# A change to a kernel

A Trainium2 kernel in raw Bass. Each change is traced through the code before it is run; then its result is given, and at the end why.

## The inputs

From the reference program:

~~~python
D_MODEL = 1024
BATCH = 1
SEQ = 256
DEPTH = 2
CHUNK = 64
N_A = DEPTH // 2
N_B = DEPTH - N_A
EPS = 1e-6
POOL_WINDOWS = (2, 4, 8, 16)
N_POOL = len(POOL_WINDOWS)
POOL_GD = D_MODEL // N_POOL
N_HEADS = 8
QK_NOPE = 128
QK_ROPE = 64
V_DIM = 128
Q_RANK = 384
KV_RANK = 256
ROPE_THETA = 10000.0
ATTN_SCALE = 1.0 / math.sqrt(QK_NOPE + QK_ROPE)
Q_BLOCK = 128
N_GROUPS = 4
EXPERTS_PER_GROUP = 8
N_EXPERTS = N_GROUPS * EXPERTS_PER_GROUP
TOP_K = 2
D_EXPERT = 512
ROW_BLOCK = 256
RMS_EPS = 1e-6
D_FF = 2816
DA_HEADS = 4
DA_HEAD_DIM = 64
DA_V_DIM = 2 * DA_HEAD_DIM
DA_WIDTH = DA_HEADS * DA_V_DIM
ML_HEADS = 4
ML_QK_DIM = 64
ML_V_DIM = 128
ML_WIDTH = ML_HEADS * ML_V_DIM
ML_CONV = 4
ML_QK_COLS = 2 * ML_HEADS * ML_QK_DIM
MIX_WIDTH = DA_WIDTH + ML_WIDTH
COLS = (DA_HEADS * 2 * DA_HEAD_DIM, DA_HEADS * 2 * DA_HEAD_DIM, DA_WIDTH,
        ML_QK_COLS, ML_WIDTH, ML_WIDTH, 2 * ML_HEADS)
SPLIT_IDX = tuple(int(s) for s in np.cumsum(COLS)[:-1])
def setup_inputs(seed=0):
    out = dict(first_inputs(seed))
    for name, value in second_inputs(seed + 1).items():
        if name != "x":
            out[name + "_2"] = value
    return out
def setup_inputs(seed=0):
    import zlib
    import numpy as np
    out = dict(_drawn_inputs(seed))
    spreads = {}
    factors = {'kv_norm': 5.195, 'q_norm': 8.0, 'router_group_b': 5.728, 'ml_conv_b_2': 7.256}
    for name, (base, spread) in spreads.items():
        noise = np.random.default_rng([zlib.crc32(name.encode()), seed]).standard_normal(out[name].shape)
        drawn = base * np.exp(spread * noise) if base else spread * noise
        out[name] = __import__('jax').numpy.asarray(drawn.astype(out[name].dtype))
    for name, factor in factors.items():
        out[name] = (out[name] * factor).astype(out[name].dtype)
    return out
~~~

## The kernel

This version passes the check below. Parts that the changes do not touch are left out, as marked.

~~~python
import math
from contextlib import ExitStack
import numpy as np
import concourse.bass as bass
from concourse import mybir
F32 = mybir.dt.float32
F32R = mybir.dt.float32r
U32 = mybir.dt.uint32
ALU = mybir.AluOpType
ACT = mybir.ActivationFunctionType
AX = mybir.AxisListType
EPS = 1e-6
NS = 6
SLOT = 4096
C = 32
CAP = 32
NEG = -1e30
BIG = 65536.0
# ... lines 19 to 36 left out
ROWS = {}
# ... lines 38 to 43 left out
NROWS = _o
PLAN = ["pool", "moe0", "mla", "moe1", "fin", "ffn00", "mix0", "ffn01", "ffn10", "mix1", "ffn11"]
class Eng:
    def __init__(self, sem):
        self.sem, self.n, self.ops, self.seen = sem, 0, [], {}
    def wait(self, *toks):
        for t in toks:
# ... lines 51 to 56 left out
            if v > 0 and self.seen.get(sem.name, 0) < v:
                self.seen[sem.name] = v
                self.ops.append(lambda e, sem=sem, v=v: e.wait_ge(sem, v))
    def __call__(self, fn, *toks, sig=True):
        self.wait(*toks)
        if sig:
            self.n += 1
            self.ops.append(lambda e: fn(e).then_inc(self.sem, 1))
# ... lines 65 to 67 left out
    def last(self):
        return (self.sem, self.n)
# ... lines 70 to 72 left out
def build(nc, W, plan):
    ctx = ExitStack()
    with ctx:
        top = [(nc.sbuf_base + 63) // 64 * 64]
        def sb(name, shape, dt=F32, at=None):
            size = int(np.prod(shape[1:])) * 4
            off = top[0] if at is None else at
            if at is None:
                place[name] = off
                top[0] = (off + size + 31) // 32 * 32
            return nc.alloc_sbuf_tensor_at(name, shape, dt, offset=off)
        place = {}
        def sem(name):
            return ctx.enter_context(nc.semaphore(name))
        RING = sb("RING", [128, NS, SLOT])
        X = sb("X", [128, 2, 1024])
        XS = sb("XS", [128, 2, 1024])
        HT = sb("HT", [128, 8, 256])
        CS = sb("CS", [128, NCST])
        VE = sb("VE", [128, NVEC])
        RB = sb("RB", [128, 3, 1024])
        RR = sb("RR", [128, 72])
        JK = sb("JK", [128, 1024])
        SM = sb("SM", [128, 512])
        MH = sb("MH", [128, 16])
        WK = sb("WK", [128, 13440])
        IX = sb("IX", [128, 32], U32)
        FLAG = sb("FLAG", [128, 2], U32)
        WH = sb("WH", [128, 2, 2048], F32R, at=place["RING"] + 4 * SLOT * 4)
# ... lines 102 to 107 stand in the diff
        GWL = sb("GWL", [128, 64], F32R)
        PS = ctx.enter_context(nc.psum_tensor("PS", [128, 8, 512], F32))
        pe, act, dve, pool, sp = (Eng(sem(n)) for n in ("s_pe", "s_act", "s_dve", "s_pool", "s_sp"))
        slot_sem = [sem(f"s_slot{i}") for i in range(NS)]
        def cs(name, p=128):
            o, w = CST[name]
            return CS[0:p, o:o + w]
        def ve(name):
            o, w = VEC[name]
            return VE[:, o:o + w]
        loads, freed, slot_n, breaks = [], {}, [0] * NS, {}
        active, at_slot, prior, slot_user, cover = [list(range(NS))], [0], {}, {}, {}
        def take(*parts):
            i = len(loads)
            s = active[0][at_slot[0] % len(active[0])]
            at_slot[0] += 1
            prior[i] = [slot_user.get(s), cover.pop(s, None)]
            slot_user[s] = i
            view = RING[:, s, :]
            slot_n[s] += 16 * len(parts)
            loads.append((s, [(d(view), src) for d, src in parts]))
            return i, view, (slot_sem[s], slot_n[s])
# ... lines 130 to 150 stand in the diff
            if wanted:
                src, shape, tw, last = wanted.pop(0)()
                got = split(src, shape, tw)
                if last is not None:
                    give(last, got[2])
                issued.append(got)
        def next_split():
            if not issued:
                issue()
            issue()
            return issued.pop(0)
        def want_slabs(w, o, n, rows, cut, halves):
            box = {}
            def request(j):
                if j == 0:
                    box["t"] = take((lambda v: v[:, 0:rows * n].rearrange("p (c n) -> p c n", c=rows), w))
                i, v, tw = box["t"]
                v = v[:, 0:rows * n].rearrange("p (c n) -> p c n", c=rows)
                m = rows // halves if cut == "rows" else n // halves
                part = v[:, j * m:j * m + m, :] if cut == "rows" else v[:, :, j * m:j * m + m]
                return part, part.shape[1:], tw, i if j == halves - 1 else None
            return [lambda j=j: request(j) for j in range(halves)]
        def want_ffn(l, k):
# ... lines 174 to 176 left out
            for s in range(5):
                g = want_slabs(cols(512 * s, 512), 0, 512, 8, "cols", 2)
                u = want_slabs(cols(2816 + 512 * s, 512), 0, 512, 8, "cols", 2)
                wanted.extend([g[0], u[0], g[1], u[1]])
            box = {}
            def tail(j):
                if j == 0:
                    box["t"] = take((lambda v: v[:, 0:2048].rearrange("p (c n) -> p c n", c=8), cols(2560, 256)),
                                    (lambda v: v[:, 2048:4096].rearrange("p (c n) -> p c n", c=8), cols(5376, 256)))
                i, v, tw = box["t"]
                return v[:, 2048 * j:2048 * j + 2048].rearrange("p (c n) -> p c n", c=8), (8, 256), tw, i if j else None
            wanted.extend([lambda: tail(0), lambda: tail(1)])
            for s in range(6):
# ... lines 190 to 195 stand in the diff
                wanted.extend(want_slabs(win[:, o:o + 512].rearrange("(c p) n -> p c n", p=128), 0, 512, 8, cut, 2))
            for s in range(2):
                wanted.extend(want_slabs(W["mix_w_out"][l][512 * s:512 * s + 512, :].rearrange("(c p) n -> p c n", p=128),
                                         0, 1024, 4, "rows", 2))
        def mm3(out, lt, rt_, start, stop, *toks, sig=False):
            (lh, ll), (rh, rl) = lt, rt_
            mm(out, ll, rh, start, False, *toks)
            mm(out, lh, rl, False, False)
            return mm(out, lh, rh, False, stop, sig=sig)
        def dma_sem_load(name, dst, src, *toks):
            s = sem(name)
            act.wait(*toks)
            act.ops.append(lambda e: e.dma_start(dst, src).then_inc(s, 16))
            return (s, 16)
        def row(name, dst, *toks):
            o, w = ROWS[name]
            return dma_sem_load("d_" + name, dst, W["rows"][:, o:o + w].partition_broadcast(128)
                                if W["rows"].shape[0] != 1 else W["rows"][0:1, o:o + w].to_broadcast([128, w]), *toks)
        def barrier():
            for e in (pe, act, dve, pool):
                e.wait(*[o.last() for o in (pe, act, dve, pool)])
        def mm(out, lhsT, rhs, start, stop, *toks, sig=False):
            return pe(lambda e: e.matmul(out, lhsT, rhs, start=start, stop=stop), *toks, sig=sig)
        def tr(out, in_, p, *toks, sig=False):
            ident = CS[0:p, 0:p]
            return pe(lambda e: e.transpose(out, in_, ident), *toks, sig=sig)
        def ts(out, in0, s1, s2, o0, o1, *toks):
            if s2 is None:
                return dve(lambda e: e.tensor_scalar(out, in0, s1, None, o0), *toks)
            return dve(lambda e: e.tensor_scalar(out, in0, s1, s2, o0, o1), *toks)
        def tt(out, a, b, op, *toks):
            return dve(lambda e: e.tensor_tensor(out, a, b, op), *toks)
        def stt(out, a, s, b, o0, o1, *toks):
            return dve(lambda e: e.scalar_tensor_tensor(out, a, s, b, o0, o1), *toks)
        def av(out, in_, func, *toks, **kw):
            return act(lambda e: e.activation(out, in_, func, **kw), *toks)
        def cp(out, in_, *toks):
            return dve(lambda e: e.tensor_copy(out, in_), *toks)
        def rsq(out, ss, n, *toks):
            t = pool(lambda e: e.tensor_scalar(out, ss, 1.0 / n, EPS, ALU.mult, ALU.add), *toks)
            return pool(lambda e: e.tensor_tensor(out, out, MH[:, 0:out.shape[1]], ALU.pow), t)
        def first(name, dst, src):
            s = sem(name)
            sp.ops.append(lambda e: e.dma_start(dst, src).then_inc(s, 16))
            return (s, 16)
        xsrc = W["x"].rearrange("(b p) n -> p b n", p=128)
        xt = [first("d_x0", X[:, 0, :], xsrc[:, 0, :]), first("d_x1", X[:, 1, :], xsrc[:, 1, :])]
# ... lines 243 to 247 left out
        if plan[0] != "pool":
            act.wait(*t_rows.values())
        pool(lambda e: e.memset(MH[:, :], -0.5))
        pool.wait(pool.last())
        def norm_xs(*toks):
            ss, rs = SM[:, 0:2], SM[:, 2:4]
            sq, got = [], []
# ... lines 255 to 265 left out
        def transposed(outs, src, toks, banks=(0, 1, 2, 3), nch=8, free=None):
# ... lines 267 to 287 left out
        def transposed3(gain, src, toks, chunks=range(8), banks=(0, 1, 2, 3), hi_after=None, lo_after=None,
# ... lines 289 to 302 left out
            for c in chunks:
                bk, o = place_of[c]
                h = (act.sem, base + (c - c0) + 1)
                d = stt(HTL[:, c, :], PS[:, bk, o:o + 256], gain[:, c:c + 1], HTH[:, c, :].bitcast(F32), ALU.mult,
                        ALU.subtract, t, (act.sem, base + ((c - c0) | 1) + 1), lo_after)
                done[c] = [h, d]
            return done
        def ahead():
            if not issued:
                issue()
        def post_norm(banks, rowv, half, toks, tmp, after=None):
# ... lines 314 to 362 left out
        def stage_moe(l):
# ... lines 364 to 373 left out
            def al(n):
                w[0] += n
                return WK[:, w[0] - n:w[0]]
            S = al(2048).rearrange("p (b n) -> p b n", b=2)
# ... lines 378 to 380 left out
            HG = al(512).rearrange("p (k n) -> p k n", k=4)
            HE = al(256).rearrange("p (k n) -> p k n", k=2)
            Y = al(1024)
            L = al(72).rearrange("p (b n) -> p b n", b=2)
# ... lines 385 to 391 left out
            IE = al(4).rearrange("p (b n) -> p b n", b=2)
# ... lines 393 to 441 left out
            GO = SM[:, 128:192].rearrange("p (b n) -> p b n", b=2)
# ... lines 443 to 456 left out
            barrier()
# ... lines 458 to 541 left out
        def overflow(l, GO, flag, tflag):
# ... lines 543 to 551 left out
            GS = JK[:, 0:512].rearrange("p (f n) -> p f n", f=2)
            used, tsilu, thf, tadd, tdown = {}, {}, {}, {}, {}
            for n in range(64):
# ... lines 555 to 557 left out
                o["sp"].wait(used.get(n - 2))
# ... lines 559 to 602 left out
        def stage_fin():
            tx = norm_xs()
            for b in range(2):
                xt[b] = tt(X[:, b, :], XS[:, b, :], RB[:, 2, :], ALU.mult, tx[b], t_rows["final"])
        def stage_ffn(l, k):
            ring(4)
            rt = row(f"ng{l}{1 if k == 0 else 5}", RB[:, k, :], dve.last())
            tx = norm_xs(*x_after)
            ahead()
            th = transposed3(ve(f"ng{l}{0 if k == 0 else 4}"), lambda b, c: XS[:, b, c * 128:c * 128 + 128], tx,
                             free=ps_after)
            GS = WK[:, 11264:11776].rearrange("p (k n) -> p k n", k=2)
            VV = WK[:, 11776:12288].rearrange("p (k n) -> p k n", k=2)
            bank = {bk: ps_after for bk in range(8)}
            gs, hl = {}, {}
            for fp in range(11):
                for n in range(2):
                    hi, lo, tsp, key = next_split()
                    for fq in range(2):
# ... lines 622 to 627 left out
                        if n:
                            ta = av(GS[:, f % 2, :], PS[:, bk, 0:256], ACT.Silu, t, gs.get(f - 2))
                            gs[f] = bank[bk] = tv = tt(VV[:, f % 2, :], GS[:, f % 2, :], PS[:, bk, 256:512], ALU.mult,
                                                       t, ta)
                            ta = av(HFH[:, f, :], VV[:, f % 2, :], ACT.Copy, tv)
# ... lines 633 to 638 left out
        def down_proj(pairs, bank0, acts, ready, also, chunk):
            ah, al_ = acts
            units = []
            for fp in range(pairs):
# ... lines 643 to 648 left out
                for b in ((0, 1) if fp == pairs - 1 else (None,)):
                    for fp_, (hi, lo, tsp, key) in units:
                        for c in range(2):
                            f = chunk(2 * fp_ + c)
                            for bb in (range(2) if b is None else (b,)):
                                for h in range(2):
                                    t = mm3(PS[:, bank0 + 2 * bb + h, :],
                                            (ah[:, f, bb * 128:bb * 128 + 128], al_[:, f, bb * 128:bb * 128 + 128]),
                                            (hi[:, c, h * 512:h * 512 + 512], lo[:, c, h * 512:h * 512 + 512]),
                                            f == 0, f == 2 * pairs - 1, tsp, ready[f], also, sig=(h == 1))
                        sp_free[key] = t
                    if b == 0:
                        t0 = t
                units = []
            return [t0, t]
        def banks_pool(ids):
            return {"ids": list(ids), "at": 0, "tok": {i: None for i in ids}}
        def nb(bp):
            i = bp["ids"][bp["at"] % len(bp["ids"])]
# ... lines 668 to 861 stand in the diff
            lo, lw = ROWS[f"lam{l}"]
            w = [0]
            def al(n):
                w[0] += n
                assert w[0] <= 13440, w[0]
                return WK[:, w[0] - n:w[0]]
            DQ = al(1024).rearrange("p (h n) -> p h n", h=4)
            DK = al(1024).rearrange("p (h n) -> p h n", h=4)
            DV = al(1024).rearrange("p (b n) -> p b n", b=2)
            QK = al(4 * 260).rearrange("p (c n) -> p c n", c=4)
            CO = al(1024).rearrange("p (c n) -> p c n", c=4)
# ... lines 873 to 875 left out
            P = al(4 * 384).rearrange("p (k c n) -> p k c n", k=2, c=2)
# ... lines 877 to 879 left out
            UT = al(8).rearrange("p (b h) -> p b h", b=2)
            NT = al(8).rearrange("p (b h) -> p b h", b=2)
            LT = al(8)
            T1 = al(512)
            R2 = al(256)
            TQ = T1.rearrange("p (k n) -> p k n", k=2)
            YD = al(1024).rearrange("p (b n) -> p b n", b=2)
            YM = DQ.rearrange("p h n -> p (h n)").rearrange("p (b n) -> p b n", b=2)
            cos, sin = cs("cos"), cs("sin")
            lam_init = 0.8 - 0.6 * math.exp(-0.3 * l)
            tl = dma_sem_load(f"d_lam{l}", LR, W["rows"][0:1, lo:lo + lw].to_broadcast([128, lw]), dve.last())
            tx = norm_xs(*x_after)
            ahead()
            th = transposed3(ve(f"ng{l}2"), lambda b, c: XS[:, b, c * 128:c * 128 + 128], tx, free=ps_after)
# ... lines 894 to 900 left out
            bp = banks_pool(range(4, 8))
            bp["tok"] = {i: ps_after for i in bp["ids"]}
            bk = nb(bp)
            t1 = av(GWH[:, :], ve(f"gw{l}"), ACT.Copy)
            t2 = tt(GWL[:, :], ve(f"gw{l}"), GWH[:, :].bitcast(F32), ALU.subtract, t1)
# ... lines 906 to 918 left out
            ta = ts(GI[r4, :], PS[0:4, bk, 0:256], gb[r4, 0:1], None, ALU.add, None, t)
            tb = ts(GF[r4, :], PS[0:4, bk, 256:512], gb[r4, 1:2], None, ALU.add, None, t)
# ... lines 921 to 931 left out
            pend = []
            def rotate():
                if pend:
                    bk, dst, k, tq = pend.pop()
                    t = mm(PS[:, bk, 256:512], cs("swap"), TQ[:, k, :], True, True, tq, sig=True)
                    t3 = tt(dst, TQ[:, k, :], cos, ALU.mult, tq)
                    t4 = bp["tok"][bk] = tt(R2, PS[:, bk, 256:512], sin, ALU.mult, t, rot[0])
                    rot[0] = rot[k + 1] = tt(dst, dst, R2, ALU.add, t3, t4)
# ... lines 940 to 974 left out
            def scores(h):
                for d in range(2):
                    bk = d
                    for i in range(2):
                        o = PS[:, bk, 0:128] if i == 0 else PS[:, bk, 128:384]
                        t = mm(o, DQ[64 * d:64 * d + 64, h, i * 128:i * 128 + 128],
                               DK[64 * d:64 * d + 64, h, 0:128 + 128 * i], True, True, bt[bk], qk_done, sig=True)
                    p = P[:, h % 2, d, :]
                    bt[bk] = t = stt(p, PS[:, bk, 0:384], 0.125, mask, ALU.mult, ALU.add, t, pu.get(h - 2))
                    q = 4 * (h % 2) + 2 * d
                    m, s = SM[:, 32 + q:34 + q], SM[:, 40 + q:42 + q]
                    for i, (a, z) in enumerate(((0, 128), (128, 384))):
                        tm = dve(lambda e, i=i, a=a, z=z, m=m, p=p: e.tensor_reduce(m[:, i:i + 1], p[:, a:z], AX.X,
                                                                                     ALU.max, negate=True), t)
                    for i, (a, z) in enumerate(((0, 128), (128, 384))):
                        te = av(p[:, a:z], p[:, a:z], ACT.Exp, tm, bias=m[:, i:i + 1], accum_out=s[:, i:i + 1])
                    exps[h, d] = te
# ... lines 992 to 1001 left out
            def values(h):
                bk = 2
                for j in range(3):
                    t = tr(PS[:, bk, j * 128:j * 128 + 128], P[:, h % 2, 0, j * 128:j * 128 + 128], 128, at[h], bt[bk],
                           sig=(j == 2))
                pu[h] = t
                bt[bk] = t = av(AT[:, h % 2, :], PS[:, bk, 0:384], ACT.Copy, t, used.get(h - 2))
                at[h] = t
# ... lines 1010 to 1111 left out
            def wts(h):
# ... lines 1113 to 1125 left out
                te = av(e, e, ACT.Exp, ta, tb)
# ... lines 1127 to 1130 left out
            def num(h):
                e = E[h % 2]
                bo = 2 + h % 2
# ... lines 1134 to 1144 left out
                for b in range(2):
                    sqm.append(av(JK[:, 0:128], YM[:, b, h * 128:h * 128 + 128], ACT.Square, t, act.last(),
                                  accum_out=ssm[:, 4 * b + h:4 * b + h + 1]))
            def out_unit(s, ready):
                hi, lo, tsp, key = next_split()
                for c in range(2):
                    f = 2 * s + c
                    for b in range(2):
                        for h in range(2):
                            t = mm3(PS[:, 4 + 2 * b + h, :],
                                    (HTH[:, f, b * 128:b * 128 + 128], HTL[:, f, b * 128:b * 128 + 128]),
                                    (hi[:, c, h * 512:h * 512 + 512], lo[:, c, h * 512:h * 512 + 512]),
                                    f == 0, False, tsp, ready[f], bt[4], sig=(b + h == 2))
                sp_free[key] = t
# ... lines 1159 to 1178 left out
            both = [next_split(), issued.pop(0)]
            for b in range(2):
                for s, (hi, lo, tsp, key) in enumerate(both):
                    for c in range(2):
                        f = 4 + 2 * s + c
                        for h in range(2):
                            t = mm3(PS[:, 4 + 2 * b + h, :],
                                    (HTH[:, f, b * 128:b * 128 + 128], HTL[:, f, b * 128:b * 128 + 128]),
                                    (hi[:, c, h * 512:h * 512 + 512], lo[:, c, h * 512:h * 512 + 512]),
                                    False, f == 7, tsp, thm[f], sig=(h == 1))
                    sp_free[key] = t
                if b == 0:
                    t0 = t
            dve.wait(rt)
            tmp = CO.rearrange("p c n -> p (c n)"), WK[:, 1024:2048]
            ps_after[:] = post_norm((4, 6), RB[:, 2, :], 1.0, [t0, t], tmp)
            x_after[:] = [t]
        ps_after, x_after = [], []
        stages = {"pool": stage_pool, "moe0": lambda: stage_moe(0), "moe1": lambda: stage_moe(1), "mla": stage_mla,
                  "fin": stage_fin, "mix0": lambda: stage_mix(0), "mix1": lambda: stage_mix(1)}
        for l in range(2):
# ... lines 1200 to 1206 stand in the diff
        for n, name in enumerate(plan):
            if name[:3] in ("ffn", "mix") and n and plan[n - 1][:3] in ("ffn", "mix"):
                pass
            else:
                barrier()
                ps_after[:], x_after[:] = [], []
            stages[name]()
        for i in range(len(loads) + 1):
            if i in breaks:
                sp.wait(breaks[i][0])
                sp.ops.append(breaks[i][1])
            if i == len(loads):
                break
            s, parts = loads[i]
            before, over = prior[i]
            if before is not None:
                sp.wait(freed[before])
            sp.wait(over)
            for dst, src in parts:
                sp.ops.append(lambda e, dst=dst, src=src, s=s: e.dma_start(dst, src).then_inc(slot_sem[s], 16))
        s_out = sem("s_out")
        sp.wait(dve.last(), act.last(), pe.last(), *t_rows.values())
        sp.ops.append(lambda e: e.dma_start(W["out"].rearrange("(b p) n -> p b n", p=128), X[:, :, :]).then_inc(s_out, 16))
        sp.ops.append(lambda e: e.wait_ge(s_out, 16))
        block = ctx.enter_context(nc.Block())
        @block.sync
        def _(e):
            sp.play(e)
        @block.tensor
        def _(e):
            pe.play(e)
        @block.vector
        def _(e):
            dve.play(e)
        @block.scalar
        def _(e):
            act.play(e)
        @block.gpsimd
        def _(e):
            pool.play(e)
def constants():
# ... lines 1248 to 1272 left out
    for g, win in enumerate((2, 4, 8, 16)):
        for t in range(256):
            lo = max(t + 1 - win, 0)
# ... lines 1276 to 1299 left out
    rows = np.zeros((1, NROWS), np.float32)
# ... lines 1301 to 1319 left out
    vec, rows = layouts(a)
# ... lines 1321 to 1325 left out
    W = {k: nc.dram_tensor("in_" + k, v.shape, mybir.dt.from_np(v.dtype), kind="ExternalInput").ap()
         for k, v in f.items()}
# ... lines 1328 to 1334 left out
    W = declare(nc, f)
# ... lines 1336 to 1338 left out
~~~

## The check

Each version is built for the chip and then run in the instruction-level simulator with its race detector on. The run must end, and the outputs must be finite and agree with the reference within bounds. A version can fail by a data race, a semaphore race, a deadlock, NaN or inf, wrong values, a read of memory that it has not written, or a refusal by the build. The simulator fills memory that was never written with NaN and refuses most reads of bytes that still belong to an earlier tile.

## Change 1, to the kernel above

~~~diff
--- before.py
+++ after.py
@@ -102,6 +102,7 @@
         WL = sb("WL", [128, 2, 2048], F32R, at=place["RING"] + 5 * SLOT * 4)
         HTH = sb("HTH", [128, 8, 256], F32R, at=place["HT"])
         HTL = sb("HTL", [128, 8, 256], F32R, at=place["XS"])
+        WR = sb("WR", [128, 13440], F32R, at=place["WK"])
         HFH = sb("HFH", [128, 22, 256], F32R, at=place["WK"])
         HFL = sb("HFL", [128, 22, 256], F32R, at=place["WK"] + 22 * 1024)
         GWH = sb("GWH", [128, 64], F32R)
@@ -130,21 +131,32 @@
         def give(i, tok):
             freed[i] = tok
         def ring(n):
-            if n == NS and len(active[0]) < NS:
+            now = active[0]
+            if n == len(now):
+                return
+            turn = [now[(at_slot[0] + k) % len(now)] for k in range(len(now))]
+            if n == NS:
                 for s in range(4, NS):
                     cover[s] = [dve.last(), act.last(), pe.last()]
-            active[0] = list(range(n))
-        sp_n, sp_free = [0], {}
+            else:
+                fresh[0] = 2
+            active[0] = [s for s in turn if s < n] + [s for s in range(n) if s not in turn]
+            at_slot[0] = 0
+        sp_n, sp_free, fresh = [0], {}, [0]
         def split(src, shape, tw):
             k = sp_n[0] % 2
             sp_n[0] += 1
-            a, b = shape
-            hi, lo = (z[:, k, 0:a * b].rearrange("p (a b) -> p a b", a=a) for z in (WH, WL))
+            a, n = shape[0], int(np.prod(shape))
+            flat = [z[:, k, 0:n].rearrange("p (a b) -> p a b", a=a) for z in (WH, WL)]
+            hi, lo = flat if len(shape) == 2 else [
+                z.rearrange("p a (b c) -> p a b c", b=shape[1]) for z in flat]
             before = sp_free.get(sp_n[0] - 2)
-            if sp_n[0] <= 2 or before is None:
+            if fresh[0]:
+                fresh[0] -= 1
                 before = [freed.get(slot_user.get(s)) for s in (4, 5)]
             t1 = av(hi, src, ACT.Copy, tw, before)
             t2 = tt(lo, src, hi.bitcast(F32), ALU.subtract, t1, before)
+            hi, lo = flat
             return hi, lo, [t1, t2], sp_n[0]
         wanted, issued = [], []
         def issue():
@@ -190,6 +202,35 @@
                 n = 4 if s < 5 else 2
                 wanted.extend(want_slabs(wout[512 * s:512 * s + 128 * n, :].rearrange("(c p) n -> p c n", p=128), 0, 1024,
                                          n, "rows", n // 2))
+        def want_mla():
+            def chunks(w):
+                return w.rearrange("(c p) n -> p c n", p=128)
+            def over(n, c, w, parts):
+                box = {}
+                def request(j):
+                    if j == 0:
+                        box["t"] = take(*[(lambda v, o=o: v[:, o:o + n].rearrange("p (c n) -> p c n", c=c), x)
+                                          for o, x in w])
+                    i, v, tw = box["t"]
+                    pick, shape = parts[j]
+                    return pick(v), shape, tw, i if j == len(parts) - 1 else None
+                wanted.extend([lambda j=j: request(j) for j in range(len(parts))])
+            def by(v, n, c):
+                return v[:, 0:n].rearrange("p (c n) -> p c n", c=c)
+            over(2560, 8, [(0, chunks(W["w_dkv"]))],
+                 [(lambda v: by(v, 2560, 8)[:, :, 0:256], (8, 256)),
+                  (lambda v: by(v, 2560, 8)[:, :, 256:320].unsqueeze(2).to_broadcast([128, 8, 2, 64]), (8, 2, 64))])
+            over(3072, 8, [(0, chunks(W["wq_down"][0]))],
+                 [(lambda v, j=j: by(v, 3072, 8)[:, 4 * j:4 * j + 4, :], (4, 384)) for j in range(2)])
+            over(2048, 2, [(0, chunks(W["w_uk"])), (2048, chunks(W["w_uv"]))],
+                 [(lambda v, j=j: by(v[:, 2048 * j:2048 * j + 2048], 2048, 2), (2, 1024)) for j in range(2)])
+            for q in range(2):
+                def heads(v):
+                    return by(v, 2304, 3).rearrange("p c (h n) -> p c h n", h=4)
+                over(2304, 3, [(0, chunks(W["wq_up"][0][:, q * 768:q * 768 + 768]))],
+                     [(lambda v: heads(v)[:, :, :, 0:128], (3, 4, 128)), (lambda v: heads(v)[:, :, :, 128:192], (3, 4, 64))])
+            for s in range(2):
+                wanted.extend(want_slabs(chunks(W["wo"][0][512 * s:512 * s + 512, :]), 0, 1024, 4, "rows", 2))
         def want_mix(l):
             win = W["mix_w_in"][l]
             for o, cut in ((0, "cols"), (512, "cols"), (1024, "rows"), (1536, "cols"), (2048, "rows"), (2560, "rows")):
@@ -668,194 +709,236 @@
             bp["at"] += 1
             return i
         def stage_mla():
+            ring(4)
             w = [0]
-            def al(n):
+            def al(n, of=None):
                 w[0] += n
-                assert w[0] <= 13440
-                return WK[:, w[0] - n:w[0]]
-            QN = al(2048).rearrange("p (h n) -> p h n", h=8)
-            HK = QN
-            KN = al(2048).rearrange("p (h n) -> p h n", h=8)
+                assert w[0] <= 13440, w[0]
+                return (WK if of is None else of)[:, w[0] - n:w[0]]
+            HKH = al(2048, WR).rearrange("p (h n) -> p h n", h=8)
+            QN = WK[:, 0:2048].rearrange("p (h n) -> p h n", h=8)
+            HKL = al(2048, WR).rearrange("p (h n) -> p h n", h=8)
+            KN = WK[:, 2048:4096].rearrange("p (h n) -> p h n", h=8)
             V = al(2048).rearrange("p (b n) -> p b n", b=2)
             QR = al(1024).rearrange("p (h n) -> p h n", h=4)
-            CKT = al(512).rearrange("p (c n) -> p c n", c=2)
-            CQT = al(768).rearrange("p (c n) -> p c n", c=3)
-            CKX = al(512).rearrange("p (b n) -> p b n", b=2)
-            CQX = al(768).rearrange("p (b n) -> p b n", b=2)
+            CKH, CKL = (al(512, WR).rearrange("p (c n) -> p c n", c=2) for _ in range(2))
+            CQH, CQL = (al(768, WR).rearrange("p (c n) -> p c n", c=3) for _ in range(2))
             KR = al(256)
-            P = al(768).rearrange("p (k n) -> p k n", k=2)
             PT = al(768).rearrange("p (k n) -> p k n", k=2)
-            T1, T2 = al(256), al(256)
+            TQ = al(512).rearrange("p (k n) -> p k n", k=2)
+            R2 = al(256)
+            P0 = al(1280)
+            P = P0[:, 0:1152].rearrange("p (k n) -> p k n", k=3)
+            CKX = P0[:, 0:512].rearrange("p (b n) -> p b n", b=2)
+            CQX = P0[:, 512:1280].rearrange("p (b n) -> p b n", b=2)
             cos, sin = cs("cos"), cs("sin")
             tx = norm_xs()
-            th = transposed([(ve("attn"), HT), (ve("kv_in"), HK)], XS, tx)
-            ik, v, tw = take((lambda v: v[:, 0:2560].rearrange("p (c n) -> p c n", c=8),
-                              W["w_dkv"].rearrange("(c p) n -> p c n", p=128)))
-            wk = v[:, 0:2560].rearrange("p (c n) -> p c n", c=8)
-            iq, vq, twq = take((lambda v: v[:, 0:3072].rearrange("p (c n) -> p c n", c=8),
-                                W["wq_down"][0].rearrange("(c p) n -> p c n", p=128)))
-            wq = vq[:, 0:3072].rearrange("p (c n) -> p c n", c=8)
+            ahead()
+            tb_, tk_, ta_ = {}, [], []
             for b in range(2):
                 for c in range(8):
-                    tk = mm(PS[:, 4, b * 256:b * 256 + 256], HK[:, c, b * 128:b * 128 + 128], wk[:, c, 0:256], c == 0,
-                            c == 7, tw, th, sig=(c == 7))
+                    t = tr(PS[:, c // 2, (c % 2) * 256 + b * 128:(c % 2) * 256 + b * 128 + 128],
+                           XS[:, b, c * 128:c * 128 + 128], 128, tx[b], sig=(b == 1 and c % 2 == 1))
+                    tb_[c // 2] = t
+            both = ((ve("kv_in"), HKH, HKL, tk_), (ve("attn"), HTH, HTL, ta_))
+            for j in range(4):
+                pair = [(c, PS[:, j, (c % 2) * 256:(c % 2) * 256 + 256]) for c in (2 * j, 2 * j + 1)]
+                for gain, H, Lo, _ in both:
+                    for c, o in pair:
+                        h = av(H[:, c, :], o, ACT.Copy, tb_[j], scale=gain[:, c:c + 1])
+                for gain, H, Lo, got in both:
+                    for c, o in pair:
+                        got.append([h, stt(Lo[:, c, :], o, gain[:, c:c + 1], H[:, c, :].bitcast(F32), ALU.mult,
+                                           ALU.subtract, h, tb_[3] if Lo is HTL else None)])
+            bt = {k: ta_[7] for k in range(4)}
+            hi, lo, tsp, key = next_split()
+            for b in range(2):
+                for c in range(8):
+                    tk = mm3(PS[:, 4, b * 256:b * 256 + 256],
+                             (HKH[:, c, b * 128:b * 128 + 128], HKL[:, c, b * 128:b * 128 + 128]),
+                             (hi[:, c, :], lo[:, c, :]), c == 0, c == 7, tsp, tk_[c], sig=(c == 7))
+            sp_free[key] = tk
+            hi, lo, tsp, key = next_split()
             for c in range(8):
-                for d in range(2):
-                    mm(PS[64 * d:64 * d + 64, 5, 0:256], wk[:, c, 256:320], HK[:, c, :], c == 0, c == 7)
-            for c in range(8):
-                for d in range(4):
-                    o = 288 if d % 2 == 0 else 256
-                    tr_ = mm(PS[32 * d:32 * d + 32, 5, 256:512], wk[:, c, o:o + 32], HK[:, c, :], c == 0, c == 7,
-                             sig=(c == 7 and d == 3))
-            give(ik, tr_)
-            for b in range(2):
-                for c in range(8):
-                    tq = mm(PS[:, 6 + b, 0:384], HT[:, c, b * 128:b * 128 + 128], wq[:, c, :], c == 0, c == 7, twq,
-                            sig=(c == 7))
-            give(iq, tq)
+                tr_ = mm3(PS[:, 5, 0:256], (hi[:, c, :], lo[:, c, :]), (HKH[:, c, :], HKL[:, c, :]), c == 0, c == 7, tsp,
+                          sig=(c == 7))
+            sp_free[key] = tr_
             ss, rs = SM[:, 8:12], SM[:, 12:16]
-            for b in range(2):
-                av(JK[:, 0:256], PS[:, 4, b * 256:b * 256 + 256], ACT.Square, tk, act.last(), accum_out=ss[:, b:b + 1])
-            for b in range(2):
-                av(JK[:, 0:384], PS[:, 6 + b, 0:384], ACT.Square, tq, act.last(), accum_out=ss[:, 2 + b:3 + b])
-            t1 = rsq(rs[:, 0:2], ss[:, 0:2], 256, act.last())
-            t2 = rsq(rs[:, 2:4], ss[:, 2:4], 384, act.last())
-            for b in range(2):
-                ta = ts(CKX[:, b, :], PS[:, 4, b * 256:b * 256 + 256], rs[:, b:b + 1], None, ALU.mult, None, t1)
-                tb = av(CQX[:, b, :], PS[:, 6 + b, 0:384], ACT.Copy, t2, scale=rs[:, 2 + b:3 + b])
-            t3 = tt(T1, PS[:, 5, 0:256], cos, ALU.mult, tr_)
-            t4 = tt(T2, PS[:, 5, 256:512], sin, ALU.mult, tr_)
-            tkr = tt(KR, T1, T2, ALU.add, t3, t4)
-            for c in range(2):
+            def latent(X2, ps, n, z, tok):
                 for b in range(2):
-                    t = tr(PS[:, 0, c * 256 + b * 128:c * 256 + b * 128 + 128], CKX[:, b, c * 128:c * 128 + 128], 128,
-                           ta, sig=(b + c == 2))
-            tck = tt(CKT, PS[:, 0, :].rearrange("p (c n) -> p c n", c=2),
-                     ve("kv_norm").unsqueeze(2).to_broadcast([128, 2, 256]), ALU.mult, t)
-            for c in range(3):
-                for b in range(2):
-                    t = tr(PS[:, 1 + c // 2, (c % 2) * 256 + b * 128:(c % 2) * 256 + b * 128 + 128],
-                           CQX[:, b, c * 128:c * 128 + 128], 128, tb, sig=(b == 1))
-            for c in range(3):
-                tcq = ts(CQT[:, c, :], PS[:, 1 + c // 2, (c % 2) * 256:(c % 2) * 256 + 256], ve("q_norm")[:, c:c + 1],
-                         None, ALU.mult, None, t)
-            barrier()
-            bp = banks_pool(range(8))
-            iu, vu, tu = take((lambda v: v[:, 0:2048].rearrange("p (c n) -> p c n", c=2),
-                               W["w_uk"].rearrange("(c p) n -> p c n", p=128)),
-                              (lambda v: v[:, 2048:4096].rearrange("p (c n) -> p c n", c=2),
-                               W["w_uv"].rearrange("(c p) n -> p c n", p=128)))
-            uk = vu[:, 0:2048].rearrange("p (c n) -> p c n", c=2)
-            uv = vu[:, 2048:4096].rearrange("p (c n) -> p c n", c=2)
+                    t = av(JK[:, 0:n], ps(b), ACT.Square, tok, act.last(), accum_out=ss[:, z + b:z + b + 1])
+                t = rsq(rs[:, z:z + 2], ss[:, z:z + 2], n, t)
+                return [ts(X2[:, b, :], ps(b), rs[:, z + b:z + b + 1], None, ALU.mult, None, t) for b in range(2)]
+            def parts_of(H, Lo, gain, tok, ps):
+                h = [av(H[:, c, :], o, ACT.Copy, tok, scale=gain[:, c:c + 1]) for c, o in enumerate(ps)][-1]
+                return [stt(Lo[:, c, :], o, gain[:, c:c + 1], H[:, c, :].bitcast(F32), ALU.mult, ALU.subtract, h)
+                        for c, o in enumerate(ps)]
+            tckx = latent(CKX, lambda b: PS[:, 4, b * 256:b * 256 + 256], 256, 0, tk)
+            tq0 = av(TQ[:, 0, :], PS[:, 5, 0:256], ACT.Copy, tr_)
+            for j in range(2):
+                hi, lo, tsp, key = next_split()
+                for cc in range(4):
+                    c = 4 * j + cc
+                    for b in range(2):
+                        tq = mm3(PS[:, 6 + b, 0:384],
+                                 (HTH[:, c, b * 128:b * 128 + 128], HTL[:, c, b * 128:b * 128 + 128]),
+                                 (hi[:, cc, :], lo[:, cc, :]), c == 0, c == 7, tsp, ta_[c], sig=(cc == 3))
+                sp_free[key] = tq
+                if j == 0:
+                    t = mm(PS[:, 5, 256:512], cs("swap"), TQ[:, 0, :], True, True, tq0, sig=True)
+                    t3 = tt(KR, TQ[:, 0, :], cos, ALU.mult, tq0)
+                    t4 = tt(R2, PS[:, 5, 256:512], sin, ALU.mult, t)
+                    tkr = tt(KR, KR, R2, ALU.add, t3, t4)
+                    for c in range(2):
+                        for b in range(2):
+                            t = tr(PS[:, 0, c * 256 + b * 128:c * 256 + b * 128 + 128], CKX[:, b, c * 128:c * 128 + 128],
+                                   128, tckx, bt[0], sig=(b + c == 2))
+                    tck = parts_of(CKH, CKL, ve("kv_norm"), t, [PS[:, 0, 256 * c:256 * c + 256] for c in range(2)])
+                    bt[0] = tck
+            tcqx = latent(CQX, lambda b: PS[:, 6 + b, 0:384], 384, 2, tq)
+            bp = banks_pool(range(4, 8))
+            bp["tok"] = {4: tckx, 5: tkr, 6: tcqx, 7: tcqx}
+            hi, lo, tsp, key = next_split()
             for h in range(8):
                 if h % 2 == 0:
                     bk = nb(bp)
                 for c in range(2):
-                    t = mm(PS[:, bk, (h % 2) * 256:(h % 2) * 256 + 256], uk[:, c, h * 128:h * 128 + 128], CKT[:, c, :],
-                           c == 0, c == 1, tu, bp["tok"][bk], sig=(c == 1))
+                    t = mm3(PS[:, bk, (h % 2) * 256:(h % 2) * 256 + 256],
+                            (hi[:, c, h * 128:h * 128 + 128], lo[:, c, h * 128:h * 128 + 128]),
+                            (CKH[:, c, :], CKL[:, c, :]), c == 0, c == 1, tsp, tck, bp["tok"][bk], sig=(c == 1))
                 if h % 2 == 1:
-                    bp["tok"][bk] = cp(KN[:, h - 1:h + 1, :], PS[:, bk, :].rearrange("p (h n) -> p h n", h=2), t)
+                    bp["tok"][bk] = tkn = cp(KN[:, h - 1:h + 1, :], PS[:, bk, :].rearrange("p (h n) -> p h n", h=2), t)
+            sp_free[key] = t
+            for c in range(3):
+                for b in range(2):
+                    t = tr(PS[:, 1 + c // 2, (c % 2) * 256 + b * 128:(c % 2) * 256 + b * 128 + 128],
+                           CQX[:, b, c * 128:c * 128 + 128], 128, tcqx, bt[1], sig=(b == 1))
+            tcq = parts_of(CQH, CQL, ve("q_norm"), t,
+                           [PS[:, 1 + c // 2, (c % 2) * 256:(c % 2) * 256 + 256] for c in range(3)])
+            bt[1] = bt[2] = tcq
+            hi, lo, tsp, key = next_split()
             for b in range(2):
                 for hf in range(2):
                     bk = nb(bp)
                     for c in range(2):
-                        t = mm(PS[:, bk, :], CKT[:, c, b * 128:b * 128 + 128], uv[:, c, hf * 512:hf * 512 + 512], c == 0,
-                               c == 1, bp["tok"][bk], sig=(c == 1))
-                    bp["tok"][bk] = av(V[:, b, hf * 512:hf * 512 + 512], PS[:, bk, :], ACT.Copy, t)
-            give(iu, t)
-            for q in range(2):
-                i, v, tw = take((lambda v: v[:, 0:2304].rearrange("p (c n) -> p c n", c=3),
-                                 W["wq_up"][0][:, q * 768:q * 768 + 768].rearrange("(c p) n -> p c n", p=128)))
-                v = v[:, 0:2304].rearrange("p (c n) -> p c n", c=3)
+                        t = mm3(PS[:, bk, :], (CKH[:, c, b * 128:b * 128 + 128], CKL[:, c, b * 128:b * 128 + 128]),
+                                (hi[:, c, hf * 512:hf * 512 + 512], lo[:, c, hf * 512:hf * 512 + 512]), c == 0, c == 1,
+                                tsp, bp["tok"][bk], sig=(c == 1))
+                    bp["tok"][bk] = tv = av(V[:, b, hf * 512:hf * 512 + 512], PS[:, bk, :], ACT.Copy, t)
+            sp_free[key] = t
+            pend, rot = [], {0: tkr, 1: tkr, 2: None}
+            tqn, tqr = {}, {}
+            def q_nope(q):
+                hi, lo, tsp, key = next_split()
                 for hh in range(4):
                     h = 4 * q + hh
                     if h % 2 == 0:
                         bk = nb(bp)
                     for c in range(3):
-                        t = mm(PS[:, bk, (h % 2) * 256:(h % 2) * 256 + 256], v[:, c, hh * 192:hh * 192 + 128],
-                               CQT[:, c, :], c == 0, c == 2, tw, bp["tok"][bk], sig=(c == 2))
+                        t = mm3(PS[:, bk, (h % 2) * 256:(h % 2) * 256 + 256],
+                                (hi[:, c, hh * 128:hh * 128 + 128], lo[:, c, hh * 128:hh * 128 + 128]),
+                                (CQH[:, c, :], CQL[:, c, :]), c == 0, c == 2, tsp, tcq, bp["tok"][bk], sig=(c == 2))
                     if h % 2 == 1:
-                        bp["tok"][bk] = av(QN[:, h - 1:h + 1, :], PS[:, bk, :].rearrange("p (h n) -> p h n", h=2),
-                                           ACT.Copy, t)
-                for pr in range(2):
+                        bp["tok"][bk] = tqn[h] = tqn[h - 1] = av(
+                            QN[:, h - 1:h + 1, :], PS[:, bk, :].rearrange("p (h n) -> p h n", h=2), ACT.Copy, t)
+                sp_free[key] = t
+            def rotate():
+                if pend:
+                    bk, pr, k, tq = pend.pop()
+                    t = mm(PS[:, bk, 256:512], cs("swap"), TQ[:, k, :], True, True, tq, sig=True)
+                    t3 = tt(QR[:, pr, :], TQ[:, k, :], cos, ALU.mult, tq)
+                    t4 = bp["tok"][bk] = tt(R2, PS[:, bk, 256:512], sin, ALU.mult, t, rot[0])
+                    rot[0] = rot[k + 1] = tqr[pr] = tt(QR[:, pr, :], QR[:, pr, :], R2, ALU.add, t3, t4)
+            def q_rope(q):
+                hi, lo, tsp, key = next_split()
+                for k in range(2):
                     bk = nb(bp)
                     for c in range(3):
-                        for d in range(2):
-                            o = (2 * pr + d) * 192 + 128
-                            mm(PS[64 * d:64 * d + 64, bk, 0:256], v[:, c, o:o + 64], CQT[:, c, :], c == 0, c == 2,
-                               bp["tok"][bk])
-                    for c in range(3):
-                        for d in range(4):
-                            o = (2 * pr + d // 2) * 192 + 128 + (32 if d % 2 == 0 else 0)
-                            t = mm(PS[32 * d:32 * d + 32, bk, 256:512], v[:, c, o:o + 32], CQT[:, c, :], c == 0, c == 2,
-                                   sig=(c == 2 and d == 3))
-                    t3 = tt(T1, PS[:, bk, 0:256], cos, ALU.mult, t, dve.last())
-                    bp["tok"][bk] = t4 = tt(T2, PS[:, bk, 256:512], sin, ALU.mult, t)
-                    tt(QR[:, 2 * q + pr, :], T1, T2, ALU.add, t3, t4)
-                give(i, t)
-            barrier()
-            OT = HT
+                        t = mm3(PS[:, bk, 0:256], (hi[:, c, k * 128:k * 128 + 128], lo[:, c, k * 128:k * 128 + 128]),
+                                (CQH[:, c, :], CQL[:, c, :]), c == 0, c == 2, tsp, bp["tok"][bk], sig=(c == 2))
+                    tq = av(TQ[:, k, :], PS[:, bk, 0:256], ACT.Copy, t, rot[k + 1])
+                    rotate()
+                    pend.append((bk, 2 * q + k, k, tq))
+                sp_free[key] = t
             scale = 1.0 / math.sqrt(192.0)
             mask = cs("mask")
-            pt, pv, prob = {}, {}, {}
-            bt = {bk: None for bk in range(8)}
+            pt, pv, prob, ready = {}, {}, {}, {}
             def scores(h):
                 bk = h % 2
                 pr, dp = h // 2, 64 * (h % 2)
                 for i in range(2):
                     o = PS[:, bk, 0:128] if i == 0 else PS[:, bk, 128:384]
                     n = 128 + 128 * i
-                    mm(o, QN[:, h, i * 128:i * 128 + 128], KN[:, h, 0:n], True, False, bt[bk])
-                    t = mm(o, QR[dp:dp + 64, pr, i * 128:i * 128 + 128], KR[dp:dp + 64, 0:n], False, True, sig=True)
-                p = P[:, h % 2, :]
-                bt[bk] = t = stt(p, PS[:, bk, 0:384], scale, mask, ALU.mult, ALU.add, t, prob.get(h - 2))
-                m, s = SM[:, 32 + 2 * (h % 2):34 + 2 * (h % 2)], SM[:, 40 + 2 * (h % 2):42 + 2 * (h % 2)]
+                    mm(o, QN[:, h, i * 128:i * 128 + 128], KN[:, h, 0:n], True, False, bt[bk], tqn[h], tkn)
+                    t = mm(o, QR[dp:dp + 64, pr, i * 128:i * 128 + 128], KR[dp:dp + 64, 0:n], False, True, tqr[pr],
+                           tkr, sig=True)
+                p = P[:, h % 3, :]
+                bt[bk] = t = stt(p, PS[:, bk, 0:384], scale, mask, ALU.mult, ALU.add, t, prob.get(h - 3))
+                m, s = SM[:, 32 + 2 * (h % 3):34 + 2 * (h % 3)], SM[:, 40 + 2 * (h % 3):42 + 2 * (h % 3)]
                 for i, (a, z) in enumerate(((0, 128), (128, 384))):
                     tm = dve(lambda e, i=i, a=a, z=z: e.tensor_reduce(m[:, i:i + 1], p[:, a:z], AX.X, ALU.max,
                                                                       negate=True), t)
                 for i, (a, z) in enumerate(((0, 128), (128, 384))):
                     te = av(p[:, a:z], p[:, a:z], ACT.Exp, tm, bias=m[:, i:i + 1], accum_out=s[:, i:i + 1])
-                tr1 = dve(lambda e: e.reciprocal(s, s), te)
+                pt[h] = te
+            def weigh(h):
+                p, s = P[:, h % 3, :], SM[:, 40 + 2 * (h % 3):42 + 2 * (h % 3)]
+                t = dve(lambda e: e.reciprocal(s, s), pt[h])
                 for i, (a, z) in enumerate(((0, 128), (128, 384))):
-                    pt[h] = ts(p[:, a:z], p[:, a:z], s[:, i:i + 1], None, ALU.mult, None, tr1)
-            def values(h):
-                bk = 2 + h % 2
-                p = P[:, h % 2, :]
+                    pt[h] = ts(p[:, a:z], p[:, a:z], s[:, i:i + 1], None, ALU.mult, None, t)
+            def turn(h):
                 for j in range(3):
-                    t = tr(PS[:, bk, j * 128:j * 128 + 128], p[:, j * 128:j * 128 + 128], 128, pt[h], bt[bk],
+                    t = tr(PS[:, 2, j * 128:j * 128 + 128], P[:, h % 3, j * 128:j * 128 + 128], 128, pt[h], bt[2],
                            sig=(j == 2))
                 prob[h] = t
-                bt[bk] = t = av(PT[:, h % 2, :], PS[:, bk, 0:384], ACT.Copy, t, pv.get(h - 2))
+                bt[2] = pt[h] = av(PT[:, h % 2, :], PS[:, 2, 0:384], ACT.Copy, t, pv.get(h - 2))
+            def values(h):
                 q = PT[:, h % 2, :]
-                bo = 4 + h % 2
                 v0, v1 = V[:, 0, h * 128:h * 128 + 128], V[:, 1, h * 128:h * 128 + 128]
-                mm(PS[:, bo, 0:128], v0, q[:, 0:128], True, True, t, bt[bo])
-                mm(PS[:, bo, 128:256], v0, q[:, 128:256], True, False)
-                pv[h] = mm(PS[:, bo, 128:256], v1, q[:, 256:384], False, True, sig=True)
-                bt[bo] = cp(OT[:, h, :], PS[:, bo, 0:256], pv[h])
-            for h in range(9):
-                if h < 8:
-                    scores(h)
-                if h:
-                    values(h - 1)
-            barrier()
-            out_proj(W["wo"][0], OT)
-            for b in range(2):
-                tt(X[:, b, :].rearrange("p (a n) -> p a n", a=2), X[:, b, :].rearrange("p (a n) -> p a n", a=2),
-                   PS[:, 2 * b:2 * b + 2, :], ALU.add, pe.last())
-            xt[:] = [dve.last()] * 2
-        def out_proj(w, src):
-            for s in range(2):
-                i, v, tw = take((lambda v: v.rearrange("p (c n) -> p c n", c=4),
-                                 w[512 * s:512 * s + 512, :].rearrange("(c p) n -> p c n", p=128)))
-                v = v.rearrange("p (c n) -> p c n", c=4)
-                for c in range(4):
-                    for b in range(2):
-                        for h in range(2):
-                            t = mm(PS[:, 2 * b + h, :], src[:, 4 * s + c, b * 128:b * 128 + 128],
-                                   v[:, c, h * 512:h * 512 + 512], s + c == 0, s * 4 + c == 7, tw, sig=(b + h == 2))
-                give(i, t)
-            return t
+                mm(PS[:, 3, 0:128], v0, q[:, 0:128], True, True, pt[h], bt[3], tv)
+                mm(PS[:, 3, 128:256], v0, q[:, 128:256], True, False)
+                pv[h] = mm(PS[:, 3, 128:256], v1, q[:, 256:384], False, True, sig=True)
+                t = av(HTH[:, h, :], PS[:, 3, 0:256], ACT.Copy, pv[h])
+                bt[3] = ready[h] = tt(HTL[:, h, :], PS[:, 3, 0:256], HTH[:, h, :].bitcast(F32), ALU.subtract, t)
+            def out_unit(units, blocks=(0, 1)):
+                for s, (hi, lo, tsp, key) in units:
+                    for c in range(2):
+                        f = 2 * s + c
+                        for b in blocks:
+                            for h in range(2):
+                                t = mm3(PS[:, 4 + 2 * b + h, :],
+                                        (HTH[:, f, b * 128:b * 128 + 128], HTL[:, f, b * 128:b * 128 + 128]),
+                                        (hi[:, c, h * 512:h * 512 + 512], lo[:, c, h * 512:h * 512 + 512]),
+                                        f == 0, f == 7, tsp, ready[f], bp["tok"][4 + 2 * b + h], sig=(h == 1))
+                    sp_free[key] = t
+                return t
+            q_nope(0)
+            q_rope(0)
+            q_nope(1)
+            rotate()
+            scores(0)
+            q_rope(1)
+            weigh(0)
+            scores(1)
+            rotate()
+            weigh(1)
+            for h in range(8):
+                turn(h)
+                if h < 6:
+                    scores(h + 2)
+                values(h)
+                if h < 6:
+                    weigh(h + 2)
+                if h == 3:
+                    out_unit([(0, next_split())])
+                if h == 5:
+                    out_unit([(1, next_split())])
+            last = [(2, next_split()), (3, issued.pop(0))]
+            for b in range(2):
+                t = out_unit(last, (b,))
+                x = X[:, b, :].rearrange("p (a n) -> p a n", a=2)
+                xt[b] = tt(x, x, PS[:, 4 + 2 * b:6 + 2 * b, :], ALU.add, t)
+            x_after[:] = [t]
         def stage_mix(l):
             ring(4)
             rt = row(f"ng{l}3", RB[:, 2, :], dve.last())
@@ -1200,7 +1283,9 @@
             for k in range(2):
                 stages[f"ffn{l}{k}"] = lambda l=l, k=k: stage_ffn(l, k)
         for name in plan:
-            if name.startswith("ffn"):
+            if name == "mla":
+                want_mla()
+            elif name.startswith("ffn"):
                 want_ffn(int(name[3]), int(name[4]))
             elif name.startswith("mix"):
                 want_mix(int(name[3]))
~~~

### Trace

1. Hunks in order.
- `WR`: an F32R view of `WK`, placed at `place["WK"]`.
- `ring`: keeps slot rotation, resets `at_slot`, sets `fresh[0] = 2` on shrinking. `split`: accepts 4-D sources and uses `fresh` for the first two waits.
- `want_mla`: queues units for `w_dkv`, `wq_down`, `w_uk`/`w_uv`, `wq_up`, `wo`.
- `stage_mla`: rewritten with hi/lo operands, a swap matmul for rope, three P buffers, PSUM banks 0-7. `out_proj` is removed.
- Plan loop: `want_mla()` is called for "mla".

2. Space. The `al` calls give 2048·3 = 6144, QR 7168, CKH/CKL 8192, CQH/CQL 9728, KR 9984, PT 10752, TQ 11264, R2 11520, P0 12800. The assert allows 13440. P needs 1152 and CKX+CQX need 1280, so both fit P0. `WR` adds no bytes.

3. Does the unit queue match its consumers? Queue: dkv latent, dkv rope, down 0, down 1, uk, uv, nope0, rope0, nope1, rope1, wo 0-3, making 14. `ahead()` issues 1. Calls of `next_split` run: kv, rope, j=0, j=1, uk, uv, `q_nope(0)`, `q_rope(0)`, `q_nope(1)`, `q_rope(1)`, h==3, h==5, then `last`. That is 13 calls, each issuing one more, so call 13 issues unit 14 and `issued.pop(0)` takes it. Nothing of ffn00 is fetched early, and the order agrees.

4. Are the half buffers of WH/WL protected? Splits 1 and 2 take the `fresh` branch and wait on the freed tokens of the last users of slots 4 and 5. Call 2 issues split 3, which needs `sp_free[1]`: `sp_free[key] = tk` precedes it. Call 11 issues split 12 and needs `sp_free[10]`, set in `q_rope(1)`. Call 13 issues split 14 and needs `sp_free[12]`, set by the h==5 unit. Each is present when read.

5. Returning to six slots for moe1: the printed lines do not show whether moe calls `ring(NS)`. If it does, `cover` for slots 4 and 5 holds the last tokens of DVE, ACT and PE, and the next take waits on them. At ffn00 `ring(4)` sets `fresh` again, and splits 15 and 16 wait for moe1's frees. If it does not, four slots remain and `sp_free` continues. Moe's own slot demand and the overflow loads are left out.

6. Shapes in `split`. The rope part of dkv is `(8, 2, 64)`: n=1024, flat [128,8,128], hi viewed as [128,8,2,64], and the source step 0 is a read only. Nope: (3,4,128), n=1536, flat [128,3,512]. Rope: (3,4,64), n=768. All are at most 2048, with three free dims, inside the operand's step/count pairs. `hi, lo = flat` restores 3-D for the matmuls. Rope column block k holds heads 4q+2k and 4q+2k+1, which is `QR` row 2q+k = h//2, so `scores` finds them.

7. HTL lies on XS. Can a low part overwrite XS while PE still transposes it? The HTL `stt` waits `tb_[3]`, whose final value comes from b=1, c=7, the last transpose. The Trainium skill's TensorE page says matmuls complete in program order, so all sixteen have read XS.

8. Bank sharing of ACT and DVE at the start. For bank j ACT runs four copies, and `h` ends as the fourth. Every `stt` waits that `h`. ACT may then go to bank j+1 while DVE reads bank j: different banks. PE waits `bt = ta_[7]`, a later DVE token covering banks 0-3 by FIFO. That meets the Trainium skill's PSUM page rule to guard by bank.

9. Latents. Bank 4: Square on ACT, `rsq` on pool, then `ts` on DVE, chained. Bank 5: `tq0` on ACT, then the swap matmul waits `tq0`, then DVE waits `t`. Banks 6 and 7 accumulate over j=0,1 with `start` only at c==0; the work between goes to banks 5 and 0, so no zero region is cleared. `bp["tok"]` for 4..7 is tckx, tkr, tcqx, tcqx, each the last reader.

10. Overlays. KN covers HKL, whose last reader is `tr_`; `cp` waits a later PE token. QN covers HKH by the same order. P covers CKX and CQX: the first P write waits the scores matmul, issued after all latent transposes. HTH is rewritten in `values` after `pv[h]`, far behind the down-projection.

11. Bank and TQ rotation. uk takes 4-7, uv 4-7, nope0 4,5, rope0 6,7, nope1 4,5, rope1 6,7. In `q_rope(0)` k=0, TQ[0] waits `rot[1] = tkr`; the key swap and product are behind it. k=1 runs `rotate()` on bank 6, whose matmul waits the ACT copy. After `q_nope(1)`, `rotate()` clears bank 7. In `q_rope(1)` bank 6 waits its `t4`, and TQ[0] waits `tqr[0]`, which follows the swap. The last `rotate()` sets `tqr[3]` before `scores(6)`. R2 waits `rot[0]`.

12. Attention loop. h=0: `turn(0)` waits `weigh(0)`; `scores(2)` uses P[2] and bank 0 after its `stt`. h=1: `scores(3)` returns to P[0] and waits `prob[0]`. h=5: `scores(7)` waits `prob[4]`. The m and s columns (32-37, 40-45) are separate and guarded by the same chain: `stt(h+3)` follows the turn, which follows weigh and exp. Bank 3 is read by ACT, then by DVE after `t`; PE waits `bt[3]`. PT waits `pv[h-2]`. Closures capture `m`, `p` and `s` local to each call.

13. Output. At h==3, f=0,1 use `ready[0..1]`, and `start` sits at f==0 in whole banks 4-7, whose tokens are the QN copies and rotate's `t4`. h==5 gives f=2,3; the tail gives 4-7 per block. `xt[0]` reads banks 4,5 while PE is on 6,7. The removed barriers are replaced by tkn, tv, tqn, tqr, tck, tcq and others such as `ready`, each named at its reader.

14. Can it deadlock? Each compute wait names an earlier emitted token. A load waits for the split or the last matmul that freed the earlier load of its slot, emitted before the later take. No cycle appears.

15. Numerics: three products of hi/lo parts keep near-fp32 precision; rope uses the `swap`, `cos` and `sin` that mix uses on the same two-by-64 layout, though the table itself is not printed.

16. Forecast: no fault stands. The riskiest access is HTL written over XS, closed by `tb_[3] if Lo is HTL else None`. What remains is the unseen moe interplay with the ring. A pass is expected.

Verdict before the run: it passes the check (chance of passing: 84 in 100).

### Result

The version passed the check.

## Why change 1 passed

A near version failed with a data race:

~~~text
PsumBankConflict: PSUM bank conflict (core 0): DVE READ(PS) and the earlier Activation READ(PS) both use PSUM bank 0, partitions 0-31, and nothing orders them: the earlier instruction is Activation instruction #83 and engine DVE is only synchronized with Activation instructions through #74.
Prior Instruction I-24374 : ACT Activation out=[dt.float32r@HTH_65_set+256:[[2048, 128], [1, 256]]] in=[dt.float32@PS_set+256:[[4096, 128], [1, 256]], 0, dt.float32@VE_54_set+17:[[857, 128], [1, 1]], 0] func=ActivationFunctionType.Copy  update:S[s_act]++1
[cut]
~~~

From that version to this one (the hunks that bear on the fault; one other is left out):

~~~diff
--- before.py
+++ after.py
@@ -741,12 +741,14 @@
                            XS[:, b, c * 128:c * 128 + 128], 128, tx[b], sig=(b == 1 and c % 2 == 1))
                     tb_[c // 2] = t
-            th = []
-            for gain, H, Lo in ((ve("kv_in"), HKH, HKL), (ve("attn"), HTH, HTL)):
-                for c in range(8):
-                    o = PS[:, c // 2, (c % 2) * 256:(c % 2) * 256 + 256]
-                    h = av(H[:, c, :], o, ACT.Copy, tb_[c // 2], scale=gain[:, c:c + 1])
-                    th.append([h, stt(Lo[:, c, :], o, gain[:, c:c + 1], H[:, c, :].bitcast(F32), ALU.mult,
-                                      ALU.subtract, h, tb_[3])])
-            tk_, ta_ = th[0:8], th[8:16]
+            both = ((ve("kv_in"), HKH, HKL, tk_), (ve("attn"), HTH, HTL, ta_))
+            for j in range(4):
+                pair = [(c, PS[:, j, (c % 2) * 256:(c % 2) * 256 + 256]) for c in (2 * j, 2 * j + 1)]
+                for gain, H, Lo, _ in both:
+                    for c, o in pair:
+                        h = av(H[:, c, :], o, ACT.Copy, tb_[j], scale=gain[:, c:c + 1])
+                for gain, H, Lo, got in both:
+                    for c, o in pair:
+                        got.append([h, stt(Lo[:, c, :], o, gain[:, c:c + 1], H[:, c, :].bitcast(F32), ALU.mult,
+                                           ALU.subtract, h, tb_[3] if Lo is HTL else None)])
             bt = {k: ta_[7] for k in range(4)}
             hi, lo, tsp, key = next_split()
@@ -768,4 +770,8 @@
                 t = rsq(rs[:, z:z + 2], ss[:, z:z + 2], n, t)
                 return [ts(X2[:, b, :], ps(b), rs[:, z + b:z + b + 1], None, ALU.mult, None, t) for b in range(2)]
+            def parts_of(H, Lo, gain, tok, ps):
+                h = [av(H[:, c, :], o, ACT.Copy, tok, scale=gain[:, c:c + 1]) for c, o in enumerate(ps)][-1]
+                return [stt(Lo[:, c, :], o, gain[:, c:c + 1], H[:, c, :].bitcast(F32), ALU.mult, ALU.subtract, h)
+                        for c, o in enumerate(ps)]
             tckx = latent(CKX, lambda b: PS[:, 4, b * 256:b * 256 + 256], 256, 0, tk)
             tq0 = av(TQ[:, 0, :], PS[:, 5, 0:256], ACT.Copy, tr_)
@@ -788,9 +794,5 @@
                             t = tr(PS[:, 0, c * 256 + b * 128:c * 256 + b * 128 + 128], CKX[:, b, c * 128:c * 128 + 128],
                                    128, tckx, bt[0], sig=(b + c == 2))
-                    tck = []
-                    for c in range(2):
-                        o, g = PS[:, 0, c * 256:c * 256 + 256], ve("kv_norm")[:, c:c + 1]
-                        h = av(CKH[:, c, :], o, ACT.Copy, t, scale=g)
-                        tck.append([h, stt(CKL[:, c, :], o, g, CKH[:, c, :].bitcast(F32), ALU.mult, ALU.subtract, h)])
+                    tck = parts_of(CKH, CKL, ve("kv_norm"), t, [PS[:, 0, 256 * c:256 * c + 256] for c in range(2)])
                     bt[0] = tck
             tcqx = latent(CQX, lambda b: PS[:, 6 + b, 0:384], 384, 2, tq)
@@ -812,9 +814,6 @@
                     t = tr(PS[:, 1 + c // 2, (c % 2) * 256 + b * 128:(c % 2) * 256 + b * 128 + 128],
                            CQX[:, b, c * 128:c * 128 + 128], 128, tcqx, bt[1], sig=(b == 1))
-            tcq = []
-            for c in range(3):
-                o, g = PS[:, 1 + c // 2, (c % 2) * 256:(c % 2) * 256 + 256], ve("q_norm")[:, c:c + 1]
-                h = av(CQH[:, c, :], o, ACT.Copy, t, scale=g)
-                tcq.append([h, stt(CQL[:, c, :], o, g, CQH[:, c, :].bitcast(F32), ALU.mult, ALU.subtract, h)])
+            tcq = parts_of(CQH, CQL, ve("q_norm"), t,
+                           [PS[:, 1 + c // 2, (c % 2) * 256:(c % 2) * 256 + 256] for c in range(3)])
             bt[1] = bt[2] = tcq
             hi, lo, tsp, key = next_split()
~~~

The easiest place to break was the start of `stage_mla`, where ACT and DVE both read the transposed input in PSUM banks 0 to 3. Each bank holds two chunks, and each chunk is read by an ACT copy and a DVE `stt` for each of the two gains, `kv_in` and `attn`.

The near version ran `av` then `stt` chunk by chunk, and each `stt` waited on the ACT side only for its own copy `h` (its other token, `tb_[3]`, is a PE token). The `stt` of an even chunk could then read a bank while ACT's copy of the odd chunk read the same bank. The message shows such a pair: an ACT Copy into `HTH` reading `PS_set+256`, the odd half of bank 0, against a DVE read of bank 0 synchronized only through Activation #74, while the copy is #83. The DVE instruction is not named. The near version runs all eight `kv_in` copies before the `attn` ones, and nine copies before the `attn` copy of chunk 1 is the `kv_in` copy of chunk 0, so it is likely the `stt` of that chunk.

The passing version issues all four copies of a bank first. `h` is then the last of them, so `ALU.subtract, h, tb_[3] if Lo is HTL else None` holds every DVE read of bank j behind every ACT read of it. `parts_of` does the same with `[-1]` for `CKH` and `CQH`. The rule is the PSUM page's: two engines on one bank and quadrant collide, reads against reads included. The check enforces it.

On a chip. No chip run of this version is shown, and a pass in the simulator leaves that open.

The trace in hindsight. The forecast was right. Step 8 decided it: "`h` ends as the fourth. Every `stt` waits that `h`" is the ordering that the near version lacked. The later `parts_of` calls, with the same danger in banks 0 and 1, were never traced; step 9 passes over them. Step 16 ranked HTL over XS as riskiest, though the near version had `tb_[3]` too and failed on bank sharing.

Step 5 stands as a condition on left-out lines: the printed loop calls `barrier()` for moe1 but no `ring`, and if `stage_moe` calls none either, `ring(4)` in `stage_ffn` returns early and `sp_free` continues, as the step says. Step 9 is false in "each the last reader" for bank 5: `tkr` reads only `KR` and `R2`, and the last reader of that bank is `t4`, which `tkr` waits for. Step 13 is false in "each named at its reader": the `w_uv` matmuls do not name `tck` and those of `q_rope` do not name `tcq`; they are covered because PE waited for those tokens earlier in its queue.

The pass settles the doubts of steps 5 and 15 for the simulator only; both rested on unprinted moe lines and the constant tables.

To carry over. When ACT and DVE both read one PSUM bank in halves, check that each DVE read waits for the last ACT read of the whole bank, not only for the copy of its own half.
